# A change to a kernel

A Trainium2 kernel in Tile. Each change is traced through the code before it is run; then its result is given, and at the end why.

## The inputs

From the reference program:

~~~python
D_MODEL = 1024
BATCH = 1
SEQ = 512
DEPTH = 2
GRID_W = 64
CTX_LEN = 256
N_MOD = 6
NORM_EPS = 1e-6
MLA_HEADS = 8
MLA_Q_RANK = 384
MLA_KV_RANK = 256
MLA_NOPE = 64
MLA_ROPE = 32
MLA_V = 64
ROPE_THETA = 10000.0
Q_BLOCK = 128
GDN_HEADS = 4
GDN_DK = 64
GDN_DV = 64
GDN_CONV = 3
GDN_CHUNK = 64
GLA_HEADS = 4
GLA_DK = 32
GLA_DV = 64
GLA_GATE_RANK = 16
GLA_NORMALIZER = 16.0
GLA_CHUNK = 16
FFN_HIDDEN = 2560
FFN_CONV = 3
D_MIX = MLA_HEADS * MLA_V + GDN_HEADS * GDN_DV + GLA_HEADS * GLA_DV
GDN_QKV = GDN_HEADS * (2 * GDN_DK + GDN_DV)
IN_SIZES = (MLA_Q_RANK, MLA_KV_RANK, MLA_ROPE,
            GDN_QKV, GDN_HEADS * GDN_DV, 2 * GDN_HEADS, 2 * GDN_HEADS,
            GLA_HEADS * GLA_DK, GLA_HEADS * GLA_DK, GLA_HEADS * GLA_DV, GLA_HEADS * GLA_DV,
            2 * GLA_GATE_RANK)
IN_SPLITS = tuple(int(s) for s in np.cumsum(IN_SIZES)[:-1])
D_IN_PROJ = sum(IN_SIZES)
kernel_name = 'hybrid_mla_gdn_gla_dit_block'
F32 = jnp.float32
~~~

The reference program's inputs, by name, type and shape:

~~~text
x: float32 [1, 512, 1024]
c: float32 [1, 1024]
ctx: float32 [1, 256, 1024]
c_ctx: float32 [1024]
w_ada: float32 [2, 1024, 6144]
b_ada: float32 [2, 6144]
norm_mix_pre: float32 [2, 1024]
norm_mix_post: float32 [2, 1024]
norm_ffn_pre: float32 [2, 1024]
norm_ffn_post: float32 [2, 1024]
w_in: float32 [2, 1024, 2512]
mla_q_norm: float32 [2, 384]
mla_w_uq: float32 [2, 384, 768]
mla_kv_norm: float32 [2, 256]
mla_w_ukv: float32 [2, 256, 1024]
gdn_conv_w: float32 [2, 3, 768]
gdn_a_log: float32 [2, 2, 4]
gdn_dt_bias: float32 [2, 2, 4]
gdn_norm: float32 [2, 64]
gla_w_gk: float32 [2, 2, 16, 128]
gla_b_gk: float32 [2, 2, 128]
gla_norm: float32 [2, 64]
w_out: float32 [2, 1024, 1024]
ffn_w_in: float32 [2, 1024, 5120]
ffn_b_in: float32 [2, 5120]
ffn_conv_w: float32 [2, 3, 5120]
ffn_conv_b: float32 [2, 5120]
ffn_w_out: float32 [2, 2560, 1024]
~~~

## The kernel

This version passes the check below. Parts that the changes do not touch are left out, as marked.

~~~python
import math
from contextlib import ExitStack, nullcontext
import numpy as np
import concourse.bacc as bacc
import concourse.bass as bass
import concourse.tile as tile
from concourse import mybir
from concourse.bass_utils import run_bass_kernel_spmd
F32 = mybir.dt.float32
F32R = mybir.dt.float32r
U32 = mybir.dt.uint32
AF = mybir.ActivationFunctionType
# ... lines 13 to 25 left out
KW = 772
XS, CS = (256, 768), (0, 256)
P_BA, P_G1, P_G2, P_QN, P_KVN, P_CW, P_BGK, P_FBI, P_FCW, P_FCB, P_HN, P_N = \
    0, 48, 56, 64, 67, 69, 87, 89, 129, 249, 289, 291
P_PO, P_N = P_N, P_N + 16
PA = (0, 2, 4, 6)
WP = ()
# ... lines 33 to 44 stand in the diff
MOB = 1
HB = 14
NS = 2
NL = 2
SQ0, MG, PR = 0, 0, 0
ACB, RBB = 4, 2
WB, RB = 3, 2
R3, B3 = 0, 0
NF = 3
_C = {}
# ... lines 55 to 111 left out
def drain(g):
    try:
        while True:
            next(g)
    except StopIteration as e:
        return e.value
class Net:
    def __init__(self, nc, tc, a, out, dbg=None, layers=DEPTH):
        self.nc, self.tc, self.a, self.out, self.dbg = nc, tc, a, out, dbg or {}
        self.uid, self.turn, self.ph = 0, {}, 0
        self.tags = "abcd"
# ... lines 123 to 126 left out
    def nm(self, s):
        self.uid += 1
        return f"{s}_{self.uid}"
# ... lines 130 to 132 left out
    def c(self, n):
        lo, hi = _C[n]
        return self.cst[:, lo:hi]
    def fm(self, col, n=1):
        return self.fmt[:, col:col + n]
    def dram(self, shape, tag, bufs=2):
        return self.dr.tile(shape, F32, name=self.nm(tag), tag=tag, bufs=bufs)
    def kt(self, dt=F32, name="k"):
        return self.F1.tile([128, KW], dt, name=self.nm(name), tag="k", bufs=4)
    def keep(self, tag):
        return self.F.tile([128, 512], F32, name=self.nm(tag), tag=tag, bufs=6)
    def ws(self, tag, n=512):
        return self.G.tile([128, n], F32, name=self.nm(tag), tag=tag, bufs=NF)
# ... lines 146 to 152 stand in the diff
        tags = tags or self.tags
        self.turn[tags] = n = self.turn.get(tags, -1) + 1
        t = tags[n % len(tags)]
        return self.ps.tile([128, 512], F32, name=self.nm(t), tag=t, bufs=1)
    def split(self, src, hi, lo, eng=None):
        self.nc.scalar.copy(hi, src)
        (eng or self.nc.vector).tensor_tensor(lo, src, hi.bitcast(F32), op=ALU.subtract)
    def raw(self):
        return self.W.tile([128, 1024], F32, name=self.nm("wr"), tag="wr", bufs=3)
    def wsplit(self, src, n=1024):
# ... lines 163 to 165 left out
        for o in range(0, n, 512):
            w = min(512, n - o)
            hi = self.W.tile([128, 512], F32R, name=self.nm("wh"), tag="wh", bufs=WB)
            lo = self.W.tile([128, 512], F32R, name=self.nm("wl"), tag="wl", bufs=WB)
            self.split(raw[:, o:o + w], hi[:, :w], lo[:, :w], self.nc.gpsimd if (o // 512, self.ph) in WP else None)
            his.append(hi)
            los.append(lo)
        return his, los
    def mm(self, out, l, r, start, stop):
        self.nc.tensor.matmul(out, l, r, start=start, stop=stop)
    def transpose(self, out, src):
        self.nc.tensor.transpose(out, src, self.c("ident"))
    def fprod(self, ps, wh, wl, xh, xl, segs, nk, order=None, off=256):
        drain(self.fsteps(ps, wh, wl, xh, xl, segs, nk, order, off))
    def fsteps(self, ps, wh, wl, xh, xl, segs, nk, order=None, off=256):
        for a, b in segs:
            o = ps[:, off + a:off + b]
            for n, k in enumerate(order or range(nk)):
                sl = slice((k % 4) * 128, (k % 4 + 1) * 128)
                w1, w0 = wh[k // 4][:, sl], wl[k // 4][:, sl]
                self.mm(o, w0, xh[k][:, a:b], n == 0, False)
                self.mm(o, w1, xl[k][:, a:b], False, False)
                self.mm(o, w1, xh[k][:, a:b], False, n == nk - 1)
                yield
    def pace(self, n):
        while n and self.fill:
            try:
                next(self.fill[0])
# ... lines 194 to 199 stand in the diff
    def ahead(self, n):
        return self.tc.high_priority(offset=n) if n else nullcontext()
    def small(self, n, tag, bufs=1, dt=F32):
        return self.S.tile([128, n], dt, name=self.nm(tag), tag=tag, bufs=bufs)
    def pool(self, name, side="left"):
        p = self.tc.tile_pool(name=name, bufs=1, side=side)
        return p, p.__enter__()
    @staticmethod
    def close(p):
        p.__exit__(None, None, None)
    def main(self):
        nc, tc, a = self.nc, self.tc, self.a
        ent = self.es.enter_context
        self.S = ent(tc.tile_pool(name="S", bufs=1))
        self.W = ent(tc.tile_pool(name="W", bufs=1))
        self.ps = ent(tc.tile_pool(name="ps", bufs=1, space=PSUM))
        self.dr = ent(tc.tile_pool(name="dr", bufs=1, space=bass.MemoryType.DRAM))
# ... lines 217 to 228 left out
        self.Xp, X = self.pool("X", "right")
# ... lines 230 to 233 left out
        self.bg = [self.ada(0, (0, 1), lambda: N.tile([128, 1024], F32, name=self.nm("aw"), tag="aw", bufs=8))]
        self.xt = []
        for k in range(KT):
# ... lines 237 to 239 left out
            self.xt.append(x)
# ... lines 241 to 244 left out
        later = [self.ada(0, (2, 3, 4, 5))]
        for s, rb in zip((XS, CS), rbs):
            self.prenorm(N, 0, s, rb)
        self.close(Np)
        self.close(self.Xp)
        for l in range(self.layers):
            self.layer(l, later if l == 0 else [])
    def open_H(self):
        self.Hp, H = self.pool("H")
        self.hh = [H.tile([128, T], F32R, name=self.nm("hh"), tag=f"hh{k}") for k in range(KT)]
        self.hl = [H.tile([128, T], F32R, name=self.nm("hl"), tag=f"hl{k}") for k in range(KT)]
    def layer(self, l, later):
        nc, tc, a = self.nc, self.tc, self.a
        self.l = l
        self.last = last = l == DEPTH - 1
        self.osegs = [XS] if last else [XS, CS]
        self.otiles = [2, 3, 4, 5] if last else [2, 3, 4, 5, 0, 1]
        three = [(256, 512), (512, 768)] + ([] if last else [CS])
        self.rounds = three if last or B3 else [XS, CS]
        o = 256 if last else 0
        self.ph = 0
        self.mix = [self.dram([128, T], f"mix{i}") for i in range(4)]
        self.zd = [self.dram([128, 2, T], f"zd{i}") for i in range(2)]
        md = [self.dram([128, 2, T], f"md{i}") for i in range(2)]
# ... lines 269 to 294 stand in the diff
        def mixed(i):
            f = ml[i][:, o:].bitcast(F32)
            nc.sync.dma_start(f, self.mix[i][:, o:])
# ... lines 298 to 304 stand in the diff
            x = X.tile([128, T], F32, name=self.nm("x"), tag=f"x{k}")
            nc.sync.dma_start(x[:, o:], self.xres[k][:, o:] if l else a["xT"][k])
            self.xt.append(x)
        for p in (A2p, A0p, Ap):
            self.close(p)
# ... lines 310 to 312 left out
        self.tags = "ab" if last and NL else "abcd"
# ... lines 314 to 317 left out
        for s in three if last or R3 else [XS, CS]:
            for m in range(KT):
                wh, wl = self.wsplit(a["w_out"][l, m])
                ps = self.bb()
                self.fprod(ps, wh, wl, mh, ml, [s], KT, WO[l])
                nc.scalar.copy(y[m][:, s[0]:s[1]], ps[:, 256 + s[0]:256 + s[1]])
# ... lines 324 to 327 left out
        self.close(Mp)
        self.ph = 2
        self.tags = "abcd"
        if not last:
            self.bg.append(self.ada(l + 1, range(6)))
        Up, U = self.pool("U", "right")
        if not last:
            self.xres = [self.dram([128, T], f"xres{k}", 1) for k in range(KT)]
        g = self.gate(1)
        nxt = l + 1 < self.layers
        def tail(s):
            self.l = l
            self.post(Y, 1, s, y, g)
            for k in range(KT):
                if last:
# ... lines 343 to 345 left out
            if nxt:
                if s is self.rounds[0]:
# ... lines 348 to 353 left out
        self.close(Yp)
        self.close(Np)
        self.close(Up)
        self.close(self.Xp)
        if l + 1 == self.layers:
            self.close(self.Hp)
    def load_params(self, l):
        nc, a = self.nc, self.a
        self.fmt = self.S.tile([128, P_N], F32, name=self.nm("fmt"), tag="fmt", bufs=2)
        nc.sync.dma_start(self.fmt, a["fm"][l])
        self.row = self.S.tile([128, 16], F32, name=self.nm("row"), tag="row", bufs=2)
        nc.sync.dma_start(self.row, a["rowp"][l].partition_broadcast(128))
        self.wgk = self.S.tile([32, 256], F32, name=self.nm("wgk"), tag="wgk", bufs=1)
        nc.sync.dma_start(self.wgk, a["wgk"][l])
    def coefs(self, s, r):
# ... lines 369 to 371 left out
        nc.vector.tensor_tensor(sh, m[:, 3 * s, :, r], b[:, 0:8], op=ALU.add)
        nc.vector.tensor_tensor(sc, m[:, 3 * s + 1, :, r], b[:, 8:16], op=ALU.add)
        nc.vector.scalar_tensor_tensor(sc, sc, 1.0, self.fm(P_G2 if s else P_G1, 8), op0=ALU.add, op1=ALU.mult)
        return sc, sh
    def gate(self, s):
        nc, m = self.nc, self.modTs[self.l]
        out = []
        for r in range(2):
            g = self.small(8, f"mg{r}", 2)
            nc.vector.tensor_tensor(g, m[:, 3 * s + 2, :, r], self.fm(P_BA + 24 * s + 16, 8), op=ALU.add)
            nc.vector.tensor_tensor(g, g, self.fm(P_PO + 8 * s, 8), op=ALU.mult)
            out.append(g)
        return out
# ... lines 385 to 391 left out
    def ada(self, l, mods, raw=None):
        nc = self.nc
        if l not in self.modTs:
            self.modTs[l] = self.S.tile([128, 6, 8, 2], F32, name=self.nm("modT"), tag="modT", bufs=2)
        for m in mods:
            for h in range(4):
                raws = []
                for k in range(2):
                    rt = (raw or self.raw)()
                    nc.sync.dma_start(rt, self.a["w_ada"][l, 4 * m + h, k])
                    raws.append(rt)
                pss = self.ab()
                for k in range(8):
                    q = 32 * (k % 4)
                    self.mm(pss[q:q + 32, :256], self.cT[:, k * 32:(k + 1) * 32], raws[k // 4][:, (k % 4) * 256:(k % 4 + 1) * 256], k < 4, k >= 4)
                part = self.W.tile([128, 256], F32, name=self.nm("part"), tag="part", bufs=1)
                nc.scalar.copy(part, pss[:, :256])
                for k in range(2):
                    self.mm(pss[:, 256 + 2 * k:258 + 2 * k], part[:, k * 128:(k + 1) * 128], self.c("sel2"), True, True)
                nc.vector.tensor_copy(self.modTs[l][:, m, 2 * h:2 * h + 2], pss[:, 256:260].rearrange("p (k r) -> p k r", r=2))
                yield
    def rms(self, N, src, a, b, copy=False):
        nc, n = self.nc, b - a
        nt = n // 128
        def tile(tag, bufs):
            return N.tile([128, 512], F32, name=self.nm(tag), tag=tag, bufs=bufs)[:, :n]
# ... lines 418 to 420 left out
        for k in range(KT):
            sq = acc[k] if k < 2 else tile("sq", SQB)
# ... lines 423 to 425 left out
        if MG:
            nc.vector.tensor_tensor(acc[0], acc[0], acc[1], op=ALU.add)
            acc = acc[:1]
        ps = self.ab()
        for t in range(nt):
            for i, z in enumerate(acc):
                self.mm(ps[:, t:t + 1], z[:, t * 128:(t + 1) * 128], self.ones[:, 0:1], i == 0, i == len(acc) - 1)
        r = self.small(4, "rms", 4)[:, :nt]
        self.rsqrt(r, ps[:, :nt], 1.0 / D, self.eps[:, 0:1])
        ps = self.ab()
        for t in range(nt):
            self.mm(ps[:, t * 128:(t + 1) * 128], r[:, t:t + 1].to_broadcast([128, 128]), self.c("ident"), True, True)
        if PR and not copy:
            return ps[:, :n]
        rb = tile("rb", RBB)
        nc.scalar.copy(rb, ps[:, :n])
        return rb
    def post(self, N, s, seg, y, g=None):
        nc, (a, b) = self.nc, seg
        g = (g or self.gate(s))[1 if a < 256 else 0]
        rb = self.rms(N, y, a, b)
        for k in range(KT):
            yk, xk = y[k][:, a:b], self.xt[k][:, a:b]
            nc.vector.scalar_tensor_tensor(yk, yk, g[:, k:k + 1], rb, op0=ALU.mult, op1=ALU.mult)
            (nc.vector, nc.gpsimd)[k % 2].tensor_tensor(xk, xk, yk, op=ALU.add)
    def prenorm(self, N, s, seg, rb=None):
        nc, (a, b) = self.nc, seg
        sc, sh = self.coefs(s, 1 if a < 256 else 0)
        rb = self.rms(N, self.xt, a, b) if rb is None else rb
        for k in range(KT):
            v = N.tile([128, 512], F32, name=self.nm("v"), tag="sq", bufs=SQB)[:, :b - a]
            hi, lo = self.hh[k][:, a:b], self.hl[k][:, a:b]
            if k in PA:
                nc.vector.scalar_tensor_tensor(v, self.xt[k][:, a:b], sc[:, k:k + 1], rb, op0=ALU.mult, op1=ALU.mult)
                nc.scalar.activation(hi, v, AF.Identity, bias=sh[:, k:k + 1])
                nc.vector.scalar_tensor_tensor(lo, v, sh[:, k:k + 1], hi.bitcast(F32), op0=ALU.add, op1=ALU.subtract)
            else:
# ... lines 463 to 465 left out
                nc.gpsimd.tensor_tensor(lo, v, hi.bitcast(F32), op=ALU.subtract)
    def project_in(self, later):
        nc, l, last = self.nc, self.l, self.last
        w = self.a["w_in"][l]
        XC = [XS, CS]
        o = 256 if last else 0
        def fmt(i, segs=XC):
            wh, wl = self.wsplit(w[i])
            ps = self.bb()
            yield from self.fsteps(ps, wh, wl, self.hh, self.hl, segs, KT)
            self.tick(1)
            return ps
        def gate(x):
            for i in range(2):
                ps = yield from fmt(14 + 2 * x + i, self.osegs)
                m = self.kt(name="zg")
                nc.scalar.activation(m[:, o:T], ps[:, 256 + o:], AF.Silu)
                nc.gpsimd.tensor_scalar(m[:, o:T], m[:, o:T], self.fm(P_HN + x), 1.0, op0=ALU.mult, op1=ALU.mult)
                nc.sync.dma_start(self.zd[x][:, i, o:], m[:, o:T])
        def tok(pool, tag):
            return pool.tile([128, 6, 256], F32, name=self.nm(tag), tag=tag)
        def misc():
            ps = drain(fmt(0))
# ... lines 489 to 493 left out
            for a, b in XC:
                self.mm(ps[:, 256 + a:256 + b], self.c("selkr"), self.misc[:, a:b], True, True)
            nc.scalar.copy(cse[:, :T], ps[:, 256:])
# ... lines 497 to 500 left out
            for d in range(2):
                ps = self.bb()
                for a, b in XC:
                    self.mm(ps[:, 256 + a:256 + b], self.wgk[:, d * 128:(d + 1) * 128], self.misc[0:32, a:b], True, True)
                e, m = self.kt(name="e")[:, :T], self.kt(name="m")[:, :T]
                bias = self.fm(P_BGK + d)
                nc.vector.tensor_scalar(m, ps[:, 256:], bias, 0.0, op0=ALU.add, op1=ALU.min)
# ... lines 508 to 511 left out
                self.spd.append(self.dram([128, T], f"sp{d}"))
# ... lines 513 to 515 left out
        Gp, self.G = self.pool("G", "right")
        self.ktok, self.vtok, qtok = tok(self.F, "ktok"), tok(self.F, "vtok"), tok(self.G, "qtok")
# ... lines 518 to 520 left out
        def gdn(m):
            dst = dsts[m]
            for i in range(2):
                segs = [XS] if (last and m == 2) else XC
                ps = yield from fmt(1 + 2 * m + i, segs)
                y = self.conv_silu(ps, P_CW + 3 * (2 * m + i), segs)
                for a, b in segs:
                    nt, t0 = (b - a) // 128, a // 128
                    pt = self.ab()
                    for t in range(nt):
                        c = a + t * 128 + (2 if a else 0)
                        self.transpose(pt[:, t * 128:(t + 1) * 128], y[:, c:c + 128])
# ... lines 533 to 539 stand in the diff
                                             sqv.rearrange("p (t h d) -> p t h d", h=2, d=64), axis=AX)
# ... lines 541 to 546 stand in the diff
            ps = yield from fmt(i, segs)
            z = self.kt(name="gz")
            if i == 7:
                nc.scalar.copy(z[:, :T], ps[:, 256:])
# ... lines 551 to 553 left out
        def gla_v():
            for i in range(2):
                ps = yield from fmt(18 + i)
                v, vt = self.kt(name="gvf"), self.kt(name="gvt")
                nc.scalar.copy(v[:, :T], ps[:, 256:])
                for t0, nt in ((0, 2), (2, 4)):
                    pt = self.ab()
                    for t in range(nt):
                        c = (t0 + t) * 128
                        self.transpose(pt[:, t * 128:(t + 1) * 128], v[:, c:c + 128])
                    nc.scalar.copy(vt[:, t0 * 128:(t0 + nt) * 128], pt[:, :nt * 128])
                nc.sync.dma_start(self.gvd[:, :, i * 128:(i + 1) * 128], vt[:, :T].rearrange("p (t c) -> p t c", c=128))
        def mla_in(x):
            lst, n, base, pcol, segs, oo = ((self.ckv, 2, 9, P_KVN, XC, 0), (self.cq, 3, 11, P_QN, self.osegs, o))[x]
            s0 = None
            for i in range(n):
                ps = yield from fmt(base + i, segs)
                g, sq = self.kt(name="cg"), self.kt(name="sq")
                nc.scalar.activation(sq[:, oo:T], ps[:, 256 + oo:], AF.Square)
# ... lines 573 to 575 left out
                lst.append(d)
                if s0 is not None:
                    nc.gpsimd.tensor_tensor(sq[:, oo:T], s0[:, oo:T], sq[:, oo:T], op=ALU.add)
                s0 = sq
            ps = self.ab()
            tl = range(oo // 128, 6)
            for t in tl:
                self.mm(ps[:, t:t + 1], s0[:, t * 128:(t + 1) * 128], self.ones[:, 0:1], True, True)
            ro = 0 if n == 2 else 6
            self.rsqrt(self.rr[:, ro + tl[0]:ro + 6], ps[:, tl[0]:6], 1.0 / (128 * n), self.eps[:, 0:1])
        def projections():
            yield from gla_kq(0)
# ... lines 588 to 597 stand in the diff
        misc()
        if LM == 0:
            self.bg += later
        drain(gdn(0))
        if LM == 2:
            self.bg += later
        if not last:
            drain(gdn(2))
        self.tags = "a"
        before = [gdn(1)] if last else [gdn(1), gate(0)]
        rest = projections()
        self.fill = [*before, rest]
        self.gdn_prep(qtok, ssv)
        self.close(Gp)
# ... lines 612 to 621 stand in the diff
        for g in range(2):
            ps = self.ab()
            for i in range(3):
                t = 3 * g + i
                self.transpose(ps[:, i * 128:(i + 1) * 128], self.misc[:, t * 128:(t + 1) * 128])
            nc.scalar.copy(ab[:, g * 48:(g + 1) * 48].rearrange("p (t e) -> p t e", e=16),
                           ps[:, :384].rearrange("p (t c) -> p t c", c=128)[:, :, 32:48])
        ab = ab.rearrange("p (t e) -> p t e", e=16)
        av, bv = ab[:, :, 0:8], ab[:, :, 8:16]
# ... lines 631 to 634 left out
        nc.vector.tensor_tensor(z, av, self.row[:, 8:16].unsqueeze(1).to_broadcast(sh), op=ALU.add)
# ... lines 636 to 638 left out
        nc.vector.scalar_tensor_tensor(g, z, 0.0, e, op0=ALU.max, op1=ALU.add)
# ... lines 640 to 644 left out
        nc.vector.tensor_scalar(be, be, 1.0, None, op0=ALU.add)
        nc.vector.reciprocal(be, be)
        ps = self.ab()
        cc = ps[:, 0:48].rearrange("p (t e) -> p t e", e=8)
        self.mm(cc[:, :, 0:4], self.c("triF"), g[:, :, 0:4], True, True)
        self.mm(cc[:, :, 4:8], self.c("triR"), g[:, :, 4:8], True, True)
        self.mm(ps[:, 48:96], self.c("bd64"), g.rearrange("p t e -> p (t e)"), True, True)
# ... lines 652 to 654 left out
        eg = sm("geg")
        nc.vector.tensor_tensor(ek, ps[:, 48:96].rearrange("p (t e) -> p t e", e=8), gc, op=ALU.subtract)
        nc.scalar.activation(ek, ek, AF.Exp)
        nc.scalar.activation(eg, gc, AF.Exp)
        self.egs = self.small(48, "egs", 2).rearrange("p (n h) -> p n h", h=4)
        self.eks = self.small(48, "eks", 2).rearrange("p (n h) -> p n h", h=4)
        for src, dst in ((eg, self.egs), (ek, self.eks)):
# ... lines 662 to 670 left out
        ps = self.ab()
        gmv = gm.rearrange("p c t (x h) -> p (c t x) h", h=2)
        for h2 in range(2):
            self.mm(ps[64 * h2:64 * h2 + 64, 0:48], self.ones[:, 0:64], gmv[:, :, h2], True, True)
# ... lines 675 to 680 left out
    def conv_silu(self, ps, col, segs):
# ... lines 682 to 684 left out
        lo = 258 if len(segs) == 1 else 0
        n = 770 - lo
        w = [self.fm(col + i) for i in range(3)]
        yv = y[:, lo:770]
        nc.gpsimd.tensor_scalar(yv, u[:, lo + 1:lo + 1 + n], w[1], 1.0, op0=ALU.mult, op1=ALU.mult)
        nc.vector.scalar_tensor_tensor(yv, u[:, lo:lo + n], w[0], yv, op0=ALU.mult, op1=ALU.add)
        nc.vector.scalar_tensor_tensor(yv, u[:, lo + 2:lo + 2 + n], w[2], yv, op0=ALU.mult, op1=ALU.add)
        nc.scalar.activation(yv, yv, AF.Silu)
        return y
    def padded(self, u, ps, segs, bias=None, off=256):
# ... lines 695 to 700 left out
        for a, b in segs:
            o = 1 if a == 0 else 3
            if bias is None:
                nc.scalar.copy(u[:, a + o:b + o], ps[:, off + a:off + b])
            else:
                nc.scalar.activation(u[:, a + o:b + o], ps[:, off + a:off + b], AF.Identity, bias=bias)
    def gdn_prep(self, qtok, ssv):
        nc, last = self.nc, self.last
        o = 2 if last else 0
# ... lines 710 to 713 left out
        self.KQ, self.AT, self.TT = [None] * 6, [None] * 6, [None] * 6
        for n, t in enumerate((0, 1, 2, 5, 3, 4)):
            nx = 1 if (last and t < 2) else 2
            self.gt = "bcd"[n % NF]
            ps = self.ab(self.gt)
# ... lines 719 to 725 left out
            self.KQ[t] = kq.rearrange("p (i x c) -> p i x c", i=2, x=2)
# ... lines 727 to 733 left out
    def gdn_tile(self, t):
        nc = self.nc
        need_o = not (self.last and t < 2)
        v8 = "p (e j) -> p e j"
        v4 = "p (d h j) -> p d h j"
        KQ = self.KQ[t]
# ... lines 740 to 743 left out
        ps = self.ab(self.gt)
        self.mm(ps, self.c("bd64"), E, True, True)
        nc.vector.tensor_tensor(Ev, ps.rearrange(v8, e=8), gct, op=ALU.subtract)
# ... lines 747 to 756 left out
        if need_o:
            A = self.AT[t] = self.keep("at")
            nc.gpsimd.tensor_tensor(A.rearrange(v4, d=2, h=4), mA, E4, op=ALU.mult)
        ny = 2 if need_o else 1
        for h2 in range(2):
            gv = self.ab(self.gt)[:, :256].rearrange("p (x y j) -> p x y j", x=2, y=2)
            hs = slice(64 * h2, 64 * h2 + 64)
            for x in range(2):
                for c in range(2):
                    cs = slice(c * 64, c * 64 + 64)
                    self.mm(gv[64 * c:64 * c + 64, x, :ny], KQ[hs, x, 0, cs], KQ[hs, x, :ny, cs], True, True)
            def hv(z):
                return z.rearrange("p (d x y j) -> p d x y j", d=2, x=2, y=2)[:, :, :, h2]
            bc = [128, 2, 2, 64]
            nc.vector.tensor_tensor(hv(L), hv(L), gv[:, :, 0].unsqueeze(1).to_broadcast(bc), op=ALU.mult)
            if need_o:
                nc.vector.tensor_tensor(hv(A), hv(A), gv[:, :, 1].unsqueeze(1).to_broadcast(bc), op=ALU.mult)
# ... lines 774 to 779 left out
        nc.vector.scalar_tensor_tensor(Qv, Le[:, :, 32:64], mb[:, 1:2], Qv, op0=ALU.mult, op1=ALU.add)
        def products(out, lhs, rhs):
            for e in range(8):
                for q in range(4):
                    r = slice(32 * q, 32 * q + 32)
                    self.mm(out(r, e), lhs[r, e], rhs(r, e), True, True)
            self.pace(PN)
# ... lines 787 to 789 left out
        for st in range(5):
            end = st == 4
            ps = self.ab(self.gt)
# ... lines 793 to 795 left out
            if st:
                nc.vector.tensor_tensor(Rv[:, :, 1], pv[:, :, 1], Rv[:, :, 1], op=ALU.add)
            if not end:
                nc.scalar.copy(Rv[:, :, 0], pv[:, :, 0])
            nc.vector.transpose(Qv, Rv[:, :, 1] if end else pv[:, :, 0])
        Vv = Rv[:, :, 1]
        ps = self.ab(self.gt)
# ... lines 803 to 808 left out
        for h in range(4):
            for q in range(4):
                d = 1 - q % 2
                e = 4 * d + h
                self.mm(yv[rows[q - 1 + 2 * d], e], Le[rows[q], e, 32 * d:32 * d + 32], Vv[rows[q], e], True, True)
# ... lines 814 to 817 left out
        for q in range(4):
            d = ds[q % 2]
            (nc.scalar.copy if q < 2 else nc.vector.tensor_copy)(Yv[rows[q], d], yv[rows[q], d])
        for h in range(4):
            for q in range(4):
                e = 4 * (q % 2) + h
                self.mm(xv[rows[q], e], Qv[rows[q], e], Yv[rows[q], e], True, True)
# ... lines 825 to 832 left out
    def gdn_scan(self):
        nc, l, last = self.nc, self.l, self.last
        Sb = self.C.tile([128, 2, 2, 128], F32, name=self.nm("Sb"), tag="Sb")
        nc.vector.memset(Sb, 0.0)
        ost = {}
        h4 = "p (h j) -> p h j"
# ... lines 839 to 875 stand in the diff
                            vs[half[d], h * 64:(h + 1) * 64], True, True)
                g = self.gl[:, hf, t, d].unsqueeze(2).to_broadcast([128, 2, 128])
                nc.gpsimd.tensor_tensor(Sb[:, d], Sb[:, d], g, op=ALU.mult)
                for h2 in range(2):
                    ps = slice(64 * h2, 64 * h2 + 64)
                    o = Sb[ps, d, :, 64 * h2:64 * h2 + 64]
# ... lines 882 to 912 stand in the diff
        for a, b in pieces:
            self.nc.sync.dma_start(zt[:, :, o:o + b - a], self.zd[i][:, :, a:b])
            o += b - a
        return zt
    def ungates(self, zt, i, pieces):
        o = 0
        for a, b in pieces:
            self.nc.sync.dma_start(self.md[i][:, :, a:b], zt[:, :, o:o + b - a])
            o += b - a
    def head_out(self, o, zt, cols, i):
        nc = self.nc
        y, ss = self.s1(None if i else self.C), self.small(4, f"hss{i}", 4)
        nc.scalar.activation(y, o, AF.Square)
        nc.vector.reduce_sum(ss, y.rearrange("p (h j) -> p h j", h=4), axis=AX)
# ... lines 927 to 933 stand in the diff
        for hf in range(2):
            m = zt[:, :, cols[hf]:cols[hf] + 64]
            nc.vector.tensor_tensor(m, pv[:, :, hf * 64:(hf + 1) * 64], m, op=ALU.mult)
    def gla(self):
        nc, last = self.nc, self.last
# ... lines 939 to 941 left out
        St = self.B.tile([128, 2, T], F32, name=self.nm("St"), tag="St")
        self.gv = self.B.tile([128, 6, 256], F32, name=self.nm("gv"), tag="gv")
# ... lines 944 to 948 left out
        for a, b in (CS, XS):
            n, nt = b - a, (b - a) // 128
# ... lines 951 to 958 left out
            gq = None if last and a == 0 else load(self.gqd)
# ... lines 960 to 963 left out
            for d in range(2):
                e, s = load(self.spd[d]), seg()
                nc.vector.tensor_tensor_scan(s, rm, e, 0.0, ALU.mult, ALU.add)
# ... lines 967 to 971 left out
                cum.append(s)
# ... lines 973 to 976 left out
            for d in range(2):
# ... lines 978 to 984 left out
                ps = self.ab("cd")
                for i in range(nt):
                    self.transpose(ps[:, i * 128:(i + 1) * 128], k[:, i * 128:(i + 1) * 128])
                kt = seg()
                nc.scalar.copy(kt, ps[:, :n])
                U = self.h2()
                for c in range(2):
                    hs = slice(64 * c, 64 * c + 64)
                    ps = self.ab("cd")
                    for i in range(nt):
                        for h in range(4):
                            self.mm(ps[32 * h:32 * h + 32, i * 64:(i + 1) * 64], kt[hs, i * 128 + 32 * h:i * 128 + 32 * h + 32],
                                    self.gv[hs, t0 + i, h * 64:(h + 1) * 64], True, True)
                    nc.scalar.copy(U[:, c * 256:c * 256 + nt * 64], ps[:, :nt * 64])
                steps = range(4) if a == 0 else range(4, 11)
                for st in steps:
                    c = st if d == 0 else self.rstep(st)
                    nx = st + 1 if d == 0 else self.rstep(st + 1)
                    u = (c % 2) * 256 + (c // 2 - t0) * 64
# ... lines 1004 to 1009 stand in the diff
            for d in range(2):
                q = seg()
                if d == 0:
                    nc.scalar.activation(q, Bf, AF.Exp, scale=SC)
# ... lines 1014 to 1017 left out
                qd.append(q)
            def two():
                t = self.B.tile([128, 1024], F32, name=self.nm("q2"), tag="q2", bufs=3)
# ... lines 1021 to 1024 left out
            A = self.B.tile([128, 1024], F32, name=self.nm("A"), tag="A")
            nc.gpsimd.memset(A, 0.0)
            for li, w in enumerate((32, 16, 8, 4, 2, 1, 0)):
                x = self.B.tile([128, 1024], F32, name=self.nm("x"), tag="x", bufs=2)
# ... lines 1029 to 1042 left out
                mk = self.c("glam")[:, li * 64:(li + 1) * 64].bitcast(U32).unsqueeze(1).to_broadcast([128, 2 * nt, 64])
# ... lines 1044 to 1048 left out
                for x in range(2):
                    ps = self.ab("cd")
                    pv = ps[:, :nt * 128].rearrange("p (i y j) -> p i y j", y=2, j=64)
                    rs = slice(64 * x, 64 * x + 64)
                    for i in range(nt):
                        for c in range(2):
                            cs = slice(i * 128 + c * 64, i * 128 + c * 64 + 64)
# ... lines 1056 to 1065 stand in the diff
                    b_ = self.h2()
                    bv = b_.rearrange("p (c h j) -> p c h j", c=2, h=4)
                    for c in range(2):
                        cs = (2 * t + c) * 64
                        nc.gpsimd.tensor_tensor(bv[:, c], St[:, d, cs:cs + 64].unsqueeze(1).to_broadcast([128, 4, 64]),
                                                hm.unsqueeze(2).to_broadcast([128, 4, 64]), op=ALU.mult)
                    bs.append(b_)
                ps = self.ab("cd")
                halves = [slice(64 * c, 64 * c + 64) for c in range(2)]
                for d in range(2):
                    for c, hs in enumerate(halves):
                        self.mm(ps[hs, :256], qd[d][:, sl][:, hs], bs[d][:, c * 256:(c + 1) * 256], d == 0, d == 1)
                for h in range(4):
                    for hs in halves:
                        self.mm(ps[hs, 256 + h * 64:256 + (h + 1) * 64], A[hs, h // 2 * 512 + i * 128 + h % 2 * 64:h // 2 * 512 + i * 128 + h % 2 * 64 + 64],
                                self.gv[hs, t, h * 64:(h + 1) * 64], True, True)
                o = self.s1()
                nc.scalar.copy(o, ps[:, :256])
# ... lines 1084 to 1089 stand in the diff
        nc, l, last = self.nc, self.l, self.last
        XC = [XS, CS]
        o = 256 if last else 0
        ident = self.c("ident")
        def at(tag, bufs, dt=F32, n=T):
            return A1.tile([128, n], dt, name=self.nm(tag), tag=tag, bufs=bufs)
        rkb = at("tab", 1)
        cqh, cql = ([at("cq" + z, 3, F32R) for _ in range(3)] for z in "hl")
        kvh, kvl = ([at("kv" + z, 2, F32R) for _ in range(2)] for z in "hl")
        for lst, hi, lo, x in ((self.ckv, kvh, kvl, 0), (self.cq, cqh, cql, o)):
            for d, h_, l_ in zip(lst, hi, lo):
# ... lines 1101 to 1107 left out
        ps = self.bb()
        for t in range(6):
            dk = at("dk", 2, n=128)
            nc.gpsimd.tensor_scalar(dk, ident, rk[:, t:t + 1], 1.0, op0=ALU.mult, op1=ALU.mult)
            self.mm(ps[:, 256 + t * 128:384 + t * 128], self.ones, dk, True, True)
        nc.scalar.copy(rkb, ps[:, 256:])
        self.Kd, self.Qd = [], []
# ... lines 1115 to 1121 stand in the diff
            nc.sync.dma_start(d, f)
            self.Kd.append(d)
        for e in range(2):
            rope = at("tab", 1)
            nc.sync.dma_start(rope, self.a["rope"][e])
# ... lines 1127 to 1133 stand in the diff
                nc.sync.dma_start(d[:, o:], f[:, o:])
                self.Qd.append(d)
        self.sets, self.qs = [None, None], {}
        self.pair(self.A0, 0)
        self.V = []
        wh, wl = self.wsplit(self.a["w_uv"][l])
        for t in range(6):
            ps = self.ab()
            ts = slice(t * 128, (t + 1) * 128)
            for k in range(2):
                self.mm(ps, kvl[k][:, ts], wh[k], k == 0, False)
                self.mm(ps, kvh[k][:, ts], wl[k], False, False)
                self.mm(ps, kvh[k][:, ts], wh[k], False, k == 1)
# ... lines 1147 to 1152 stand in the diff
        nope = (slice(0, 64), slice(64, 128))
        def at(tag):
            return pool.tile([128, T], F32R, name=self.nm(tag), tag=tag)
        def raw(d, o):
# ... lines 1157 to 1160 left out
        if self.sets[i] is None:
# ... lines 1162 to 1171 left out
        for e in range(2):
# ... lines 1173 to 1175 left out
            Q.append((qh, ql))
    def attention(self, A2, pairs, mh=None, ml=None, mixed=None):
        nc, l, last = self.nc, self.l, self.last
        XC = [XS, CS]
        o = 256 if last else 0
        ident = self.c("ident")
        def at(tag, bufs, dt=F32, n=T):
            return A2.tile([128, n], dt, name=self.nm(tag), tag=tag, bufs=bufs)
        for p in pairs:
            if p:
                self.pair(A2, p)
            Q, K = self.qs[p], self.sets[p % 2]
            mo = at("mo", MOB)
            for t in self.otiles:
                ts = slice(t * 128, (t + 1) * 128)
                segs = XC if t >= 2 else [CS]
# ... lines 1192 to 1194 left out
                for e in range(2):
                    ps = self.bb()
                    for x, (q_, k_) in enumerate(((1, 0), (0, 1), (0, 0))):
                        for a, b in segs:
                            self.mm(ps[:, 256 + a:256 + b], Q[e][q_][:, ts], K[e][k_][:, a:b], x == 0, x == 2)
# ... lines 1200 to 1208 left out
                    dgs.append(dg)
                    pt = at("PT", 4)
                    for j0 in range(0, nk, 4):
                        j1 = min(nk, j0 + 4)
                        tp = self.ab()
# ... lines 1214 to 1217 left out
                        else:
                            nc.scalar.copy(pt[:, j0 * 128:j1 * 128], tp[:, :(j1 - j0) * 128])
                    PT.append(pt)
                po = self.ab()
                for j in range(nk):
                    for e in range(2):
                        h = 2 * p + e
                        self.mm(po[64 * e:64 * e + 64, :128], self.V[j][:, h * 64:(h + 1) * 64], PT[e][:, j * 128:(j + 1) * 128], j == 0, j == nk - 1)
                for e in range(2):
                    self.mm(po[64 * e:64 * e + 64, 128:256], self.ones[:, :64], dgs[e], True, True)
                rd = at("rd", RB, n=128)
                nc.scalar.copy(rd, po[:, 128:256])
# ... lines 1230 to 1236 left out
    def ffn(self, U, ys, tail):
        nc, l, a = self.nc, self.l, self.a
        g, fmt = {}, self.fmt
        def ut(tag, bufs):
            return U.tile([128, KW], F32, name=self.nm(tag), tag=tag, bufs=bufs)
        def start(i, ps, off, seg):
            wh, wl = self.wsplit(a["ffn_w_in"][l, i])
            self.fprod(ps, wh, wl, self.hh, self.hl, [seg], KT, None, off)
        def hidden(j, segs, begun=None):
            lo, hi = 0 if CS in segs else 258, 770 if XS in segs else 256
            n = hi - lo
            z = []
            for i in (j, NJ + j):
# ... lines 1250 to 1252 left out
                else:
                    wh, wl = self.wsplit(a["ffn_w_in"][l, i])
                    ps, off = self.bb(), 256
                    self.fprod(ps, wh, wl, self.hh, self.hl, segs, KT)
# ... lines 1257 to 1273 left out
        def back(q, segs):
            js = range(4 * q, 4 * q + 4)
            gh, gl = [g[j][0] for j in js], [g[j][1] for j in js]
            for m in range(0, KT, 2):
                wh, wl = self.wsplit(a["ffn_w_out"][l, q, m // 2])
# ... lines 1279 to 1370 left out
~~~

## The check

Each version is built for the chip and then run in the instruction-level simulator with its race detector on. The run must end, and the outputs must be finite and agree with the reference within bounds. A version can fail by a data race, a semaphore race, a deadlock, NaN or inf, wrong values, a read of memory that it has not written, or a refusal by the build. The simulator fills memory that was never written with NaN and refuses most reads of bytes that still belong to an earlier tile. Tile gives a tile its slot at its first write; tiles of one tag take their slots in the order in which the code first writes them, while other ready work may be reordered; a deadlock over slots is found when the kernel is built.

## Change 1, to the kernel above

~~~diff
--- before.py
+++ after.py
@@ -33,12 +33,13 @@
 SQB = 3
 PD = 3
 PN = 4
-SN = (8, 8)
+SN = 5
 NE = 2
 VO = ((0, 2), (0,))
 HS, HG, HA, HM, HP = 0, 0, 0, 0, 0
 EP = (1, 1)
 WO = ((4, 5, 6, 7, 0, 1, 2, 3), (4, 5, 6, 7, 0, 1, 2, 3))
+GN = (8, 6, 5)
 SPF = 0
 XT = (2, 0, 1, 0, 1, 0, 1, 0)
 LM = 2
@@ -146,7 +147,7 @@
     def h2(self):
         return self.B.tile([128, 512], F32, name=self.nm("h"), tag="h", bufs=HB)
     def s1(self, pool=None):
-        return (pool or self.B).tile([128, 256], F32, name=self.nm("s"), tag="s", bufs=4 if pool is None else 6)
+        return (pool or self.B).tile([128, 256], F32, name=self.nm("s"), tag="s", bufs=4 if pool is None else 8)
     def bb(self):
         return self.ps.tile([128, 1024], F32, name=self.nm("bb"), tag="bb", bufs=2)
     def ab(self, tags=None):
@@ -194,6 +195,9 @@
                 n -= 1
             except StopIteration:
                 self.fill.pop(0)
+    def until(self, what):
+        while what not in self.have:
+            self.pace(1)
     def rsqrt(self, out, ss, scale, bias):
         self.nc.scalar.activation(out, ss, AF.Sqrt, bias=bias, scale=scale)
         self.nc.vector.reciprocal(out, out)
@@ -269,26 +273,37 @@
         self.md = md
         self.mix += [md[i // 2][:, i % 2] for i in range(4)]
         self.krope = self.dram([128, T], "krope")
+        F1p, self.F1 = self.pool("F1", "right")
         Fp, self.F = self.pool("F", "right")
         Cp, self.C = self.pool("C", "right")
-        F1p, self.F1 = self.pool("F1", "right")
-        F2p, self.F2 = self.pool("F2", "right")
-        self.project_in(later)
-        for p in (self.Hp, F2p, F1p, Cp, Fp):
+        rest = self.project_in(later)
+        for p in (Cp, Fp):
             self.close(p)
         Bp, self.B = self.pool("B", "right")
-        Ap, self.A = self.pool("A")
-        A0p, self.A0 = self.pool("A0")
-        A1p, A1 = self.pool("A1")
-        with self.ahead(HM):
-            self.mla_project(A1)
+        pools = []
+        def beside():
+            yield from rest
+            self.close(self.Hp)
+            for n in ("A", "A0", "A1"):
+                p, q = self.pool(n)
+                setattr(self, n, q)
+                pools.append(p)
+            yield from self.mla_project(self.A1)
+        self.tags = "ab"
+        self.fill = [beside()]
+        self.until("gla")
+        self.gla()
+        for g in self.fill:
+            drain(g)
+        self.fill = []
+        Ap, A0p, A1p = pools
         self.close(A1p)
         A2p, A2 = self.pool("A2")
-        with self.ahead(HA):
-            self.attention(A2, range(EP[l]))
-        with self.ahead(HG):
-            self.gla()
+        self.attention(A2, range(EP[l]))
+        self.close(A2p)
         self.close(Bp)
+        self.close(F1p)
+        A2p, A2 = self.pool("A2")
         self.Xp, X = self.pool("X", "right")
         Mp, M = self.pool("M", "right")
         mh, ml = ([M.tile([128, T], F32R, name=self.nm(z), tag=f"{z}{i}") for i in range(KT)] for z in ("mh", "ml"))
@@ -298,7 +313,7 @@
             self.split(f, mh[i][:, o:], ml[i][:, o:])
         for i in (*range(4, KT), *range(EP[l])):
             mixed(i)
-        self.tags = "ab"
+        self.tags = "abcd"
         self.attention(A2, range(EP[l], 4), mh, ml, mixed)
         self.xt = []
         for k in range(KT):
@@ -533,7 +548,7 @@
                     pv = pt[:, :nt * 128].rearrange("p (t c) -> p t c", c=128)
                     nc.scalar.copy(dst[:, t0:t0 + nt, i * 128:(i + 1) * 128], pv)
                     if m != 1:
-                        sq = self.F2.tile([128, 512], F32, name=self.nm("sq"), tag="sq", bufs=2)
+                        sq = self.G.tile([128, 512], F32, name=self.nm("sq"), tag="sq", bufs=2)
                         sqv = sq[:, :nt * 128]
                         nc.scalar.activation(sqv, pt[:, :nt * 128], AF.Square)
                         nc.vector.reduce_sum(ssv[:, m // 2, t0:t0 + nt, 2 * i:2 * i + 2],
@@ -541,6 +556,7 @@
         self.gkd, self.gqd = self.dram([128, T], "gkd"), self.dram([128, T], "gqd")
         self.gvd = self.dram([128, 6, 256], "gvd")
         self.cq, self.ckv = [], []
+        self.have = set()
         self.rr = self.small(12, "rr", 2)
         def gla_kq(x):
             dst, i, segs, oo = ((self.gkd, 7, XC, 0), (self.gqd, 8, self.osegs, o))[x]
@@ -588,10 +604,12 @@
             if not last:
                 yield from gla_kq(1)
             yield from gla_v()
+            self.have.add("gla")
+            yield from gate(1)
+            self.have.add("gate")
             yield from mla_in(0)
             if not last:
                 yield from mla_in(1)
-            yield from gate(1)
         if last:
             for g in (gdn(2), gate(0), gla_kq(1), mla_in(1)):
                 drain(g)
@@ -612,10 +630,8 @@
         for g in before:
             drain(g)
         self.fill = [rest]
-        self.tags = "ad"
         self.gdn_scan()
-        self.fill = []
-        drain(rest)
+        return rest
     def gdn_gates(self):
         nc, l = self.nc, self.l
         ab = self.small(96, "abt")
@@ -839,37 +855,47 @@
         b4 = [128, 4, 64]
         def s1():
             return self.s1(self.C)
+        late = []
+        def output(n, tq, zt, cols, last):
+            def go():
+                self.head_out(tq, zt[0], cols, 0)
+                if last:
+                    self.ungates(*zt)
+            return go
         for n in range(12):
             ch = (n, self.rstep(n))
             need_o = not (last and n < 4)
             half = [slice(64 * (c % 2), 64 * (c % 2) + 64) for c in ch]
-            ks = self.ab("bc")
-            for y in range(2 if need_o else 1):
-                for d in range(2):
-                    c = ch[d]
-                    for x in range(2):
-                        self.mm(ks[half[d], y * 256 + x * 128:y * 256 + x * 128 + 128],
-                                self.KQ[c // 2][:, x, y, half[d]], Sb[:, d, x], True, True)
+            ks = self.ab("b")
+            op = self.ab("d") if need_o else None
+            for y, z in ((0, ks), (1, op)):
+                if z is None:
+                    continue
+                for x in range(2):
+                    for d in range(2):
+                        self.mm(z[half[d], y * 256 + x * 128:y * 256 + x * 128 + 128],
+                                self.KQ[ch[d] // 2][:, x, y, half[d]], Sb[:, d, x], True, True)
             eg = self.egs[:, n].unsqueeze(2).to_broadcast(b4)
             r, v = s1(), s1()
             for d in range(2):
                 nc.scalar.copy(v[half[d]], self.vtok[half[d], ch[d] // 2])
             nc.vector.tensor_tensor(r.rearrange(h4, h=4), ks[:, :256].rearrange(h4, h=4), eg, op=ALU.mult)
             nc.vector.tensor_tensor(r, v, r, op=ALU.subtract)
-            self.pace(SN[0])
-            vp = self.ab("bc")
+            vp = self.ab("c")
             for h in range(4):
                 for d in range(2):
                     e = d * 4 + h
                     self.mm(vp[half[d], h * 64:(h + 1) * 64], self.TT[ch[d] // 2][half[d], e * 64:(e + 1) * 64],
                             r[half[d], h * 64:(h + 1) * 64], True, True)
-            self.pace(SN[1])
             vs = s1()
             nc.vector.tensor_tensor(vs.rearrange(h4, h=4), vp[:, :256].rearrange(h4, h=4),
                                     self.eks[:, n].unsqueeze(2).to_broadcast(b4), op=ALU.mult)
+            if need_o:
+                vn, tq = s1(), s1()
+                nc.scalar.copy(vn, vp[:, :256])
             for d in range(2):
                 t, hf = ch[d] // 2, ch[d] % 2
-                up = self.ab("bc")
+                up = self.ab("bc"[d])
                 for h in range(4):
                     x, h2 = h // 2, h % 2
                     self.mm(up[64 * h2:64 * h2 + 64, x * 64:x * 64 + 64], self.ktok[half[d], t, h * 64:(h + 1) * 64],
@@ -882,31 +908,32 @@
                     nc.vector.tensor_tensor(o, o, up[ps, :128].rearrange("p (x j) -> p x j", x=2), op=ALU.add)
             if need_o:
                 m = (3 if n < 4 else 15) - n
-                vn, tq = s1(), s1()
-                nc.vector.tensor_tensor(tq.rearrange(h4, h=4), ks[:, 256:].rearrange(h4, h=4), eg, op=ALU.mult)
-                if m < n:
-                    nc.gpsimd.tensor_tensor(tq, tq, ost[m], op=ALU.add)
-                nc.scalar.copy(vn, vp[:, :256])
-                op = self.ab("bc")
                 for h in range(4):
                     for d in range(2):
                         e = d * 4 + h
                         self.mm(op[half[d], h * 64:(h + 1) * 64], self.AT[ch[d] // 2][half[d], e * 64:(e + 1) * 64],
                                 vn[half[d], h * 64:(h + 1) * 64], True, True)
+                nc.vector.tensor_tensor(tq.rearrange(h4, h=4), op[:, 256:].rearrange(h4, h=4), eg, op=ALU.mult)
                 if m > n:
                     ost[n] = self.C.tile([128, 256], F32, name=self.nm("ost"), tag="ost", bufs=4)
                     nc.vector.tensor_tensor(ost[n], tq, op[:, :256], op=ALU.add)
-                    continue
-                nc.vector.tensor_tensor(tq, tq, op[:, :256], op=ALU.add)
+                else:
+                    nc.vector.tensor_tensor(tq, tq, op[:, :256], op=ALU.add)
+                    nc.gpsimd.tensor_tensor(tq, tq, ost[m], op=ALU.add)
+            for go in late:
+                go()
+            late = []
+            self.pace(SN)
+            if need_o and m < n:
                 if n % 2 == 0:
                     lo = min(n, m) - 1
                     pieces = [(lo * 64, lo * 64 + 256)] if n < 10 else [(256, 384), (640, 768)]
-                    zt = self.gates(0, pieces)
-                first = (4 if n >= 10 else lo) if n % 2 == 0 else first
+                    zt = (self.gates(0, pieces), 0, pieces)
+                    first = 4 if n >= 10 else lo
                 pos = [c - first if c - first < 4 else c - first - 4 for c in (n, m)]
-                self.head_out(tq, zt, [64 * pos[(hf - n) % 2] for hf in range(2)], 0)
-                if n % 2:
-                    self.ungates(zt, 0, pieces)
+                late.append(output(n, tq, zt, [64 * pos[(hf - n) % 2] for hf in range(2)], n % 2))
+        for go in late:
+            go()
     def gates(self, i, pieces):
         zt = (self.B if i else self.C).tile([128, 2, 256], F32, name=self.nm("zt"), tag="zt", bufs=2)
         o = 0
@@ -927,7 +954,7 @@
         self.rsqrt(ss, ss, 1.0 / 64, self.eps[:, 0:1])
         ov = o.rearrange("p (h j) -> p h j", h=4)
         nc.gpsimd.tensor_tensor(ov, ov, ss.unsqueeze(2).to_broadcast([128, 4, 64]), op=ALU.mult)
-        ps = self.ab("cd" if i else "bc")
+        ps = self.ab("cd" if i else "a")
         for x in range(2):
             self.transpose(ps[:, x * 128:(x + 1) * 128], o[:, x * 128:(x + 1) * 128])
         pv = ps[:, :256].rearrange("p (x c) -> p x c", x=2)
@@ -1004,6 +1031,7 @@
                     nc.vector.scalar_tensor_tensor(St[:, d, nx * 64:(nx + 1) * 64], St[:, d, c * 64:(c + 1) * 64],
                                                    gl[:, d * 12 + c:d * 12 + c + 1], U[:, u:u + 64],
                                                    op0=ALU.mult, op1=ALU.add)
+                self.pace(GN[0] * nt // 4)
             if last and a == 0:
                 continue
             qd = []
@@ -1056,10 +1084,12 @@
                             self.mm(pv[64 * c:64 * c + 64, i], kk[rs, cs], bq[rs, :, cs], True, True)
                     nc.vector.copy_predicated(A[:, x * 512:x * 512 + nt * 128].rearrange("p (e j) -> p e j", j=64), mk,
                                               ps[:, :nt * 128].rearrange("p (e j) -> p e j", j=64))
+                self.pace(GN[1] * nt // 4)
             for i in range(nt):
                 t, sl = t0 + i, slice(i * 128, (i + 1) * 128)
                 pieces = [(a + i // 2 * 256, a + i // 2 * 256 + 256)]
                 if i % 2 == 0:
+                    self.until("gate")
                     zt = self.gates(1, pieces)
                 bs = []
                 for d in range(2):
@@ -1084,6 +1114,7 @@
                 nc.vector.tensor_tensor(o, o, ps[:, 256:], op=ALU.add)
                 p0 = 128 * (i % 2)
                 self.head_out(o, zt, [p0, p0 + 64], 1)
+                self.pace(GN[2])
                 if i % 2:
                     self.ungates(zt, 1, pieces)
     def mla_project(self, A1):
@@ -1115,7 +1146,7 @@
         for p in range(4):
             wh, wl = self.wsplit(self.a["w_uk"][l, p], 256)
             ps = self.bb()
-            self.fprod(ps, wh, wl, kvh, kvl, XC, 2)
+            yield from self.fsteps(ps, wh, wl, kvh, kvl, XC, 2)
             f = at("f", 2)
             nc.vector.tensor_tensor(f, ps[:, 256:], rkb, op=ALU.mult)
             d = self.dram([128, T], f"Kd{p}")
@@ -1127,7 +1158,7 @@
             for p in range(4):
                 wh, wl = self.wsplit(self.a["w_uq"][l, 2 * p + e], 384)
                 ps = self.bb()
-                self.fprod(ps, wh, wl, cqh, cql, self.osegs, 3)
+                yield from self.fsteps(ps, wh, wl, cqh, cql, self.osegs, 3)
                 f = at("f", 2)
                 nc.vector.tensor_tensor(f[:, o:], ps[:, 256 + o:], rope[:, o:], op=ALU.mult)
                 d = self.dram([128, T], f"Qd{p}{e}")
@@ -1147,6 +1178,7 @@
             v = self.A.tile([128, 512], F32, name=self.nm("V"), tag=f"V{t}")
             nc.scalar.mul(v, ps, rk[:, t:t + 1])
             self.V.append(v)
+            yield
     def pair(self, pool, p):
         nc, i, o = self.nc, p % 2, 256 if self.last else 0
         pool = self.A0 if i == 0 else pool
~~~

### Trace

1. The hunks in order.
- Constants: `SN` becomes 5; `GN = (8, 6, 5)` is new.
- `s1`: tag "s" in pool C goes from 6 to 8 slots.
- `until`: new; paces `self.fill` until a name is in `self.have`.
- `layer`: F1 opens before F and C; F2 is gone; `rest` and `mla_project` run as fill inside `gla`; H closes and A, A0, A1 open inside `beside`; A2 opens twice; the second `attention` uses tags "abcd".
- `gdn`: `sq` moves from F2 to G.
- `self.have` is new; `projections` runs `gate(1)` before `mla_in`.
- `project_in` returns `rest` undrained; tags stay "a" during the scan.
- `gdn_scan`: `ks` on bank b, `op` on d, `vp` on c, `up` on b then c; `vn` copied earlier; `head_out` deferred one trip.
- `head_out`: bank "a" when i = 0.
- `gla`: three `pace` calls, one `until("gate")`.
- `mla_project` becomes a generator.

2. Pool order. Right side: F1, F, C open; G opens and closes in `project_in`; C and F close; B opens; later B, then F1 close; X and M open after. Left side: H is closed by `beside` once `rest` is exhausted, then A, A0, A1; A1 closes, A2 opens, closes and opens again; the final loop closes A2, A0, A. Each close takes the newest pool of its side. Does `rest` touch a closed pool? Its printed lines use `kt` (F1), `wsplit` (W), `small` (S), `dram`, and `hh`/`hl` (H), all open while it runs. `sq` in G is made only under `if m != 1`, by `gdn(0)` and `gdn(2)`, both drained ahead of `self.close(Gp)`.

3. Space. Before, `gla` ran with B, A, A0 and A2 open. Now F1 is added: 4 × 772 × 4 = 12352 bytes a partition. While `rest` runs, B lives with H: 16 × 768 × 4 = 48 KiB. B's printed tags: h 14 × 2 = 28 KiB, s 4, St 6, gv 6, q2 12, A 4, x 8, zt 4, together 72 KiB. Once H closes, A1 lives with B: ten F32R tiles of 3 KiB, tab 3, f 6, dk 1, so 40 KiB; A holds V at 6 × 2 = 12 KiB. W holds 12 + 6 + 6 + 1 = 25 KiB. Printed sum at that peak: 72 + 12 + 40 + 12 + 25 = 161 KiB, against about 208 usable according to the Trainium skill, "SBUF — State Buffer". A0 and the constants in S are left out, so the total cannot be formed; about 47 KiB must cover them.

4. How far does the fill get in the scan? 12 trips × `pace(5)` = 60 steps, plus whatever `gdn_prep` spent after `before`. One `fmt` over XC is 2 × 8 = 16 steps. In layer 0 `"gla"` is added after 16 + 16 + 32 = 64 steps; in the last layer after 48. `until("gla")` makes up any shortfall, so `gkd`, `gqd` and `gvd` are all issued before `gla` loads them. Can `until` spin on an empty fill? Both names are added inside `rest`, which `beside` runs first, so each loop ends. `zd[1]` is stored by `gate(1)`, and `self.until("gate")` precedes `self.gates(1, pieces)`.

5. Scan banks, trip n with output. `ks` (b) takes columns 0:256 and is read by `r`. `op` (d) takes 256:512. `vp` (c) is read by `vs` and by `nc.scalar.copy(vn, vp[:, :256])`. `up` for d = 0 takes b, after `r` has read `ks`. `up` for d = 1 takes c; both readers of `vp` are now issued earlier and depend only on `vp` and on an "s" slot. The next `op` waits for this trip's `tq` reads. With `last and n < 4`, `op` is None and skipped. No cycle among b, c, d.

6. Do the later matmuls into `op[:, :256]` spoil `op[:, 256:]` before `tq` reads it? The Trainium skill, "PSUM — Partial Sum Buffer", states that a first matmul clears the written bits of the bank, not its data. Every matmul here has `True, True` and nothing accumulates, so both halves remain readable. The d = 0 and d = 1 matmuls now alternate. With contraction over 128 rows for `ks` and `op[:, 256:]` there is no row tiling. For `vp` and `op[:, :256]` the row halves differ only if `ch` differs in parity; `ost` pairs n with 3 − n or 15 − n, and `head_out` uses `(hf - n) % 2`, so the halves are opposite and the writes go to different quadrants.

7. Tag "s" in C, 8 slots. A trip with output allocates r, v, vs, vn, tq, then y of the deferred `head_out`. First writes: v, r, vs, vn, tq, y. `tq` of trip n is followed by y(n−1), v, r, vs, vn, tq(n+1), y(n): it is the eighth live tile at most, counting itself and seven successors. The ninth, v(n+2), needs a slot; r, vs and vn of trip n+1 are released by work that does not wait on it. The count fits.

8. Deferred output with numbers. n = 2: m = 1, lo = 0, first = 0, pos = [2, 1]; n = 3: m = 0, pos = [3, 0], `last` = 1. n = 10: m = 5, first = 4, pos = [2, 1]; n = 11: m = 4, pos = [3, 0]. `output` binds `tq`, `zt` and `cols` as arguments, so go(3) at trip 4 uses its own values, and go(11) runs after the loop. `ost[m]` for m = 0, 1, 4, 5 is written at trip m; trips 4 to 9 store too, six tiles on `bufs=4`, while ost[4] is read at n = 11. Is that a slot shortage? With m = 15 − n: n = 4..7 store (m = 11..8 > n), and n = 8 has m = 7 < n. The count above is corrected: four stores, four slots. n = 8: lo = 6, pieces (384, 640), pos = [2, 1]; n = 9: m = 6, pos = [3, 0]. `zt` with two slots: allocated at n = 2, 8, 10, released after go(3), go(9), go(11).

9. Bank "a" is shared by `head_out` and the fill. Every printed `ab()` tile in `gla_v`, `mla_in` and `ada` is written and read between yields, so no "a" tile is held across a pace. During `gla` the fill uses "ab" and `bb`, and `gla` uses "cd". A `bb` tile is held across yields, but no printed line of the scan or `gla` takes `bb`. The V loop yields after `nc.scalar.mul(v, ps, ...)` has read its bank. `rk` comes from `rr`, written in `mla_in` before `mla_project` starts.

10. Second `attention` on a fresh A2. With EP = 1 it runs p = 1, 2, 3; `sets[1]` is first made at p = 1 in the new A2, and `sets[0]` stays in A0. The bodies of `pair` and `tick` are left out. All four tags are free by then.

11. Weighing. No printed line gives a race, a slot cycle or an unwritten read. The riskiest new accesses are the read of `op[:, 256:]` after later first matmuls, safe since only bits are cleared, and the load of `zd[1]`, closed by `self.until("gate")`. The open risk is SBUF space with B, F1 and A1 together, which would be a refusal at build and cannot be summed. The forecast is a pass, with moderate confidence.

Verdict before the run: it passes the check (chance of passing: 62 in 100).

### Result

The version passed the check. It also gave the right result on a Trainium2 chip.

## Why change 1 passed

A near version produced NaN or inf:

~~~text
NonfiniteError: zd1_110_434 has 65536 nan elements, 100%
~~~

From that version to this one:

~~~diff
--- before.py
+++ after.py
@@ -196,4 +196,7 @@
             except StopIteration:
                 self.fill.pop(0)
+    def until(self, what):
+        while what not in self.have:
+            self.pace(1)
     def rsqrt(self, out, ss, scale, bias):
         self.nc.scalar.activation(out, ss, AF.Sqrt, bias=bias, scale=scale)
@@ -289,4 +292,5 @@
         self.tags = "ab"
         self.fill = [beside()]
+        self.until("gla")
         self.gla()
         for g in self.fill:
@@ -553,4 +557,5 @@
         self.gvd = self.dram([128, 6, 256], "gvd")
         self.cq, self.ckv = [], []
+        self.have = set()
         self.rr = self.small(12, "rr", 2)
         def gla_kq(x):
@@ -600,8 +605,10 @@
                 yield from gla_kq(1)
             yield from gla_v()
+            self.have.add("gla")
+            yield from gate(1)
+            self.have.add("gate")
             yield from mla_in(0)
             if not last:
                 yield from mla_in(1)
-            yield from gate(1)
         if last:
             for g in (gdn(2), gate(0), gla_kq(1), mla_in(1)):
@@ -1083,4 +1090,5 @@
                 pieces = [(a + i // 2 * 256, a + i // 2 * 256 + 256)]
                 if i % 2 == 0:
+                    self.until("gate")
                     zt = self.gates(1, pieces)
                 bs = []
~~~

The change most easily breaks at the hand-over from `rest` to `gla`. Before it, `drain(rest)` ended `project_in`, so every projection was issued ahead of `gla`. Now `rest` is only paced, and `gla` loads DRAM tiles that `rest` stores.

The deciding rule is trace order in the code: a load traced before its store has no writer to wait for, and the simulator fills unwritten memory with NaN.

The near version ran `gate(1)` last in `projections` and had no `until`. `self.gates(1, pieces)` therefore loaded `self.zd[1]` before `nc.sync.dma_start(self.zd[x][:, i, o:], m[:, o:T])` was traced for x = 1. The message names `zd1`. Its 65536 elements equal 128 × 2 × 256, exactly one `pieces` load, and all are NaN.

The passing version moves `gate(1)` ahead of `mla_in`, adds `self.have.add("gate")` after it, and calls `self.until("gate")` before the load. The name is added only after the generator has passed both stores. `self.until("gla")` gives `gkd`, `gqd` and `gvd` the same guard: 60 scan steps fall short of the 64 that layer 0 runs ahead of the last `gvd` store, unless `gdn_prep` left steps over. No run shown here lacks only one of these guards.

The trace in hindsight. Step 4 decided it, closing the `zd[1]` load with `self.until("gate")`; its counts 60, 64 and 48 hold.

Step 3 holds: 72 + 12 + 40 + 12 + 25 = 161 KiB leaves about 47 KiB of 208, and only the tiles it did not sum were unknown. Step 8's "six tiles" was false and corrected there: four stores, n = 4 to 7. Step 5's "depend only" is too narrow: the product that writes `vs` also reads `self.eks`, which `gdn_gates` writes outside the scan, so the conclusion of no cycle stands.

Steps 3, 9 and 10 rested on left-out lines (A0, `tick`, `pair`). The pass settles the SBUF space doubt and the slot counts.

To carry over. When a producer that was drained becomes a paced generator beside its consumer, list each DRAM tile the consumer loads and check that an explicit guard, not a step count, puts the store before the load in trace order.
